# A change to a kernel

A Trainium2 kernel in Tile for eight cores. Each change is traced through the code before it is run; then its result is given, and at the end why.

## The inputs

From the reference program:

~~~python
D_MODEL = 1024
BATCH = 1
SEQ = 1024
DEPTH = 1
CHUNK = 64
D_MIX = D_MODEL
SB_HEADS = 8
SB_HEAD_DIM = 64
D_SB = SB_HEADS * SB_HEAD_DIM
CONV_GROUPS = 8
D_CONV = D_MIX - D_SB
CONV_WIDTH = 3
Q_BLOCK = 128
D_IN_PROJ = 3 * D_SB + 3 * D_CONV
PEER_HEADS = 8
N_KEYS = 128
N_EXPERTS = N_KEYS * N_KEYS
D_KEY = 256
D_HALF = D_KEY // 2
TOPK_HALF = 16
TOPK = 16
TOKEN_BLOCK = 128
EPS = 1e-6
kernel_name = "hymba_stickbreak_shortconv_peer_block"
_drawn_inputs = setup_float32
def setup_float32(seed: int = 0) -> dict:
    key = jax.random.key(0)
    ks = jax.random.split(key, 16)
    f32 = jnp.float32
    def gain(k, n):
        return (1.0 + 0.02 * jax.random.normal(k, (DEPTH, n))).astype(f32)
    return {
        "x": jax.random.normal(ks[0], (BATCH, SEQ, D_MODEL), f32),
        "norm1_g": gain(ks[1], D_MODEL),
        "w_in": jax.random.normal(ks[2], (DEPTH, D_MODEL, D_IN_PROJ), f32) * D_MODEL ** -0.5,
        "q_norm_g": gain(ks[3], SB_HEAD_DIM),
        "k_norm_g": gain(ks[4], SB_HEAD_DIM),
        "conv_w": jax.random.normal(ks[5], (DEPTH, CONV_WIDTH, D_CONV), f32) * CONV_WIDTH ** -0.5,
        "sb_out_g": gain(ks[6], D_SB),
        "conv_out_g": gain(ks[7], D_CONV),
        "w_out": jax.random.normal(ks[8], (DEPTH, D_MIX, D_MODEL), f32) * D_MIX ** -0.5,
        "norm2_g": gain(ks[9], D_MODEL),
        "peer_w_q": jax.random.normal(ks[10], (DEPTH, D_MODEL, PEER_HEADS * D_KEY), f32) * D_MODEL ** -0.5,
        "peer_sub_keys": jax.random.normal(ks[11], (DEPTH, 2, N_KEYS, D_HALF), f32) * D_HALF ** -0.5,
        "peer_u": jax.random.normal(ks[12], (DEPTH, N_EXPERTS, D_MODEL), f32) * D_MODEL ** -0.5,
        "peer_v": jax.random.normal(ks[13], (DEPTH, N_EXPERTS, D_MODEL), f32) * 0.5,
    }
def setup_float32(seed=0):
    import zlib
    import numpy as np
    out = dict(_drawn_inputs(seed))
    spreads = {}
    factors = {'q_norm_g': 11.161,
     'k_norm_g': 15.521,
     'conv_out_g': 2.81,
     'sb_out_g': 5.178,
     'norm2_g': 3.55}
    for name, (base, spread) in spreads.items():
        noise = np.random.default_rng([zlib.crc32(name.encode()), seed]).standard_normal(out[name].shape)
        drawn = base * np.exp(spread * noise) if base else spread * noise
        out[name] = __import__('jax').numpy.asarray(drawn.astype(out[name].dtype))
    for name, factor in factors.items():
        out[name] = (out[name] * factor).astype(out[name].dtype)
    return out
def setup_inputs():
    return {k: jnp.asarray(v).astype(jnp.bfloat16) for k, v in setup_float32(0).items()}
~~~

## The kernel

This version passes the check below.

~~~python
from concourse import mybir, bass
AF = mybir.ActivationFunctionType
OP = mybir.AluOpType
AX = mybir.AxisListType
BF = mybir.dt.bfloat16
F16 = mybir.dt.float16
F32 = mybir.dt.float32
I32 = mybir.dt.int32
GROUPS = [list(range(8))]
EPS = 1e-6
KB = 1024
NH = 2
TH = 512
TO = 64
BIG = 1.0e30
def input_shard_spec():
    cores = ("core_a", "core_b", "hbm")
    return {"peer_u": (None, cores, None), "peer_v": (None, cores, None)}
def kernel(tc, ins, outs):
    nc = tc.nc
    pid = nc.sync.partition_id()
    pida = nc.scalar.partition_id()
    x = ins["x"][0]
    out = outs[0][0]
    E = mybir.EngineType
    big_cm = tc.sbuf_pool(name="big", bufs=1)
    nrm_cm = tc.sbuf_pool(name="nrm", bufs=1)
    ps_cm = tc.psum_pool(name="ps", bufs=8)
    with big_cm as big, nrm_cm as nrm, ps_cm as psp:
        def bt(shape, dt, off, name):
            return big.tile(shape, dt, name=name, offset=off)
        turn = {}
        def rt(shape, dt, offs, name):
            turn[name] = turn.get(name, -1) + 1
            return bt(shape, dt, offs[turn[name] % len(offs)], name)
        def ps(shape=(128, 512), dt=F32, name="b", tag="b"):
            return psp.tile(list(shape), dt, name=name, tag=tag, bufs=3 if tag == "u" else 5)
        def bcast(dst, src, **kw):
            with tc.collective(replica_groups=GROUPS, shared_outs=[dst], sems=1) as cc:
                (r,) = cc.sems
                inc = cc.remote_dma_broadcast_einops(dst, src, remote_sem=r, **kw)
                cc.wait_inc(r, inc, acquire=[dst])
        g1t = nrm.tile([8, 128], BF, name="g1t")
        nc.scalar.dma_start(out=g1t[:], in_=ins["norm1_g"][0].rearrange("(a p) -> a p", p=128))
        xT = bt([128, 8, 1024], BF, 112 * KB, "xT")
        wraw = bt([128, 8, 6, 64], BF, 144 * KB, "wraw")
        wi = ins["w_in"][0].rearrange("(a p) (g c) -> p a g c", p=128, g=6)
        for d in range(8):
            nc.scalar.dma_start(out=wraw[:, d], in_=wi[:, d, :, bass.ds(pida * 64, 64)])
            nc.sync.dma_start_transpose(out=xT[:, d, :], in_=x[:, d * 128:(d + 1) * 128])
        gt = nrm.tile([28, 128], BF, name="gt")
        nc.vector.memset(gt[:], 0.0)
        nc.sync.dma_start(out=gt[16:17, 0:64], in_=ins["q_norm_g"][:, :])
        nc.sync.dma_start(out=gt[17:18, 0:64], in_=ins["k_norm_g"][:, :])
        nc.sync.dma_start(out=gt[17:20, 64:128], in_=ins["conv_w"][0][:, bass.ds(pid * 64, 64)])
        kT = nrm.tile([128, 2, 128], BF, name="keysT")
        for j in range(2):
            nc.sync.dma_start_transpose(out=kT[:, j, :], in_=ins["peer_sub_keys"][0, j])
        UT = [bt([128, 8, 1024], BF, 16 * KB * e, f"UT{e}") for e in range(2)]
        def load_u(e, d):
            nc.sync.dma_start_transpose(out=UT[e][:, d, :],
                                        in_=ins["peer_u"][0][e * 1024:(e + 1) * 1024, d * 128:(d + 1) * 128])
        wout = bt([128, 8, 1024], BF, 32 * KB, "wout")
        for r in range(8):
            load_u(0, r)
            if r == 0:
                nc.sync.dma_start(out=gt[0:8, :], in_=ins["norm2_g"][0].rearrange("(a p) -> a p", p=128))
                nc.sync.dma_start(out=gt[8:16, 0:64], in_=ins["sb_out_g"][0].rearrange("(a p) -> a p", p=64))
                nc.sync.dma_start(out=gt[8:16, 64:128], in_=ins["conv_out_g"][0].rearrange("(a p) -> a p", p=64))
            if r % 2 == 1:
                for half in range(2):
                    nc.sync.dma_start(out=wout[half * 64:half * 64 + 64, r - 1:r + 1],
                                      in_=ins["w_out"][0][half * 512 + (r - 1) * 64:half * 512 + (r + 1) * 64, :].rearrange("(r p) d -> p r d", p=64))
        xoT = []
        for h in range(NH):
            t = bt([128, 8, TO], BF, (144 + h) * KB, f"xoT{h}")
            nc.sync.dma_start(out=t[:], in_=xT[:, :, bass.ds(pid * TO + h * TH, TO)])
            xoT.append(t)
        wq = nrm.tile([128, 8, 256], BF, name="wq")
        ones = nrm.tile([128, 128], BF, name="ones")
        nc.vector.memset(ones[:], 1.0)
        blk = nrm.tile([128, 128], BF, name="blk")
        nc.vector.memset(blk[:], 0.0)
        nc.vector.memset(blk[0:64, 0:64], 1.0)
        nc.vector.memset(blk[64:128, 64:128], 1.0)
        idb = nrm.tile([128, 128], BF, name="idb")
        nc.gpsimd.affine_select(out=idb[:], in_=ones[:], pattern=[[1, 128]], base=0,
                                channel_multiplier=-1, compare_op=OP.is_equal, fill=0.0)
        tri = nrm.tile([128, 128], BF, name="tri")
        nc.gpsimd.affine_select(out=tri[:], in_=ones[:], pattern=[[-1, 128]], base=0,
                                channel_multiplier=1, compare_op=OP.is_gt, fill=0.0)
        hid = nrm.tile([128, 128], BF, name="hid")
        nc.gpsimd.tensor_tensor(hid[:], tri[:], idb[:], op=OP.add)
        nc.gpsimd.tensor_scalar(hid[:], hid[:], -BIG, None, op0=OP.mult)
        idf = nrm.tile([128, 128], F32, name="idf")
        nc.gpsimd.tensor_copy(idf[:], idb[:])
        iot = nrm.tile([128, 128], I32, name="iot")
        nc.gpsimd.iota(iot[:], pattern=[[1, 128]], base=0, channel_multiplier=0)
        iotc = nrm.tile([128, 50], I32, name="iotc")
        segs = []
        off = 0
        for a in range(8):
            nb = 16 // (a + 1)
            segs.append((a, off, nb))
            nc.gpsimd.iota(iotc[:, off:off + nb], pattern=[[1, nb]], base=a * 16, channel_multiplier=0)
            off += nb
        nc.gpsimd.iota(iotc[:, off:off + 8], pattern=[[16, 8]], base=8 * 16, channel_multiplier=0)
        tail_off = off
        iotm = nrm.tile([128, 128, 16], BF, name="iotm")
        nc.gpsimd.tensor_copy(iotm[:], iot[:].unsqueeze(2).to_broadcast([128, 128, 16]))
        sel = nrm.tile([128, 4, 128], BF, name="sel")
        nc.gpsimd.memset(sel[:], 0.0)
        def fill_sel():
            nc.vector.tensor_reduce(out=sel[:, 0, 0:16], in_=idb[:].rearrange("p (r i) -> p i r", i=16), axis=AX.X, op=OP.max)
            for m in range(1, 4):
                nc.vector.tensor_copy(sel[:, m, 32 * m:32 * m + 16], sel[:, 0, 0:16])
        epsc = nrm.tile([128, 1], F32, name="epsc")
        nc.vector.memset(epsc[:], EPS)
        pre = nrm.tile([128, 1], F32, name="pre")
        nc.scalar.activation(pre[:], epsc[:], AF.Sqrt)
        warm = ps(name="warm", tag="u")
        for _ in range(9):
            nc.tensor.matmul(warm[:], ones[:], ones[:, 0:1].to_broadcast([128, 512]), start=True, stop=True)
        g1p = ps([128, 8], BF, "g1p", "u")
        nc.tensor.transpose(g1p[:], g1t[:], idb[0:8, 0:8])
        g1c = nrm.tile([128, 8], F32, name="g1c")
        nc.vector.tensor_copy(g1c[:], g1p[:])
        N2 = [slice(0, 512), slice(512, 1024)]
        pj = [[ps(name=f"pj{g}{n}", tag="b" if n == 0 else "u") for n in range(2)] for g in range(3)]
        pcs = ps([128, 2, 4, 4], F32, name="pc")
        pc = [pcs[:, 0], pcs[:, 1]]
        wg = [bt([128, 384], F16, (96 + d) * KB, f"wg{d}") for d in range(8)]
        sq = [bt([128, 1024], BF, (160 + 2 * d) * KB, f"sq{d}") for d in range(8)]
        for d in range(8):
            with tc.high_priority():
                nc.vector.tensor_scalar(wg[d][:], wraw[:, d].rearrange("p g c -> p (g c)"), g1c[:, d:d + 1], None, op0=OP.mult)
            nc.vector.tensor_tensor(sq[d][:], xT[:, d, :], xT[:, d, :], op=OP.mult)
            if d % 2 == 1:
                nc.vector.tensor_tensor(sq[d][:], sq[d][:], sq[d - 1][:], op=OP.add)
        for n in range(2):
            for d in range(8):
                for g in range(3):
                    nc.tensor.matmul(pj[g][n][:], wg[d][:, g * 128:(g + 1) * 128], xT[:, d, N2[n]],
                                     start=(d == 0), stop=(d == 7))
            for j in range(4):
                for d in range(1, 8, 2):
                    c = n * 512 + j * 128
                    nc.tensor.matmul(pc[n][:, j, 0:1], sq[d][:, c:c + 128], ones[:, 0:1], start=(d == 1), stop=(d == 7))
        gp = ps([128, 28], BF, "gp")
        nc.tensor.transpose(gp[:], gt[:], idb[0:28, 0:28])
        gc = nrm.tile([128, 28], F32, name="gc")
        nc.vector.tensor_copy(gc[:], gp[:])
        gqk = nrm.tile([128, 1], F32, name="gqk")
        nc.vector.scalar_tensor_tensor(gqk[0:64], gc[0:64, 16:17], 8.0, gc[0:64, 17:18], op0=OP.mult, op1=OP.mult)
        H = slice(64, 128)
        L = slice(0, 64)
        f = []
        for n in range(2):
            o4 = 48 * KB + 8 * KB * n
            f.append(dict(
                sqk=bt([128, 512], BF, (182 + n) * KB, f"sqk{n}"),
                rr=nrm.tile([128, 3, 4], F32, name=f"rr{n}"),
                rk=nrm.tile([128, 4], F32, name=f"rk{n}"),
                wide=bt([128, 4, 2, 64], F32, o4, f"wide{n}"),
                qf=bt([64, 512], F32, o4 + 2 * KB, f"qf{n}"),
                iv=bt([64, 512], F32, o4 + 4 * KB, f"iv{n}"),
                iv2=bt([64, 512], F32, o4 + 6 * KB, f"ivq{n}"),
                q=bt([64, 512], F16, (176 + n) * KB, f"qT{n}"),
                k=bt([64, 512], F16, (178 + n) * KB, f"kN{n}"),
                vx=bt([128, 512], BF, (180 + n) * KB, f"vx{n}"),
                bc=bt([128, 512], BF, (150 + n) * KB, f"bc{n}"),
                v=bt([128, 4, 64], BF, 116 * KB + 512 * n, f"vs{n}"),
                u0=bt([128, 512], F32, 160 * KB + 8 * KB * n, f"u0{n}"),
                u=bt([128, 514], F32, 162 * KB + 8 * KB * n, f"uu{n}"),
                y=bt([128, 512], F32, 164 * KB + 8 * KB * n + 512, f"y{n}"),
                mixed=bt([128, TH], BF, (114 + n) * KB, f"mixed{n}")))
        mixed = [f[n]["mixed"] for n in range(2)]
        def squares(n):
            t = f[n]
            nc.scalar.activation(t["sqk"][:], pj[0][n][:], AF.Square)
            for j in range(4):
                nc.tensor.matmul(pc[n][:, j, 1:3], t["sqk"][:, j * 128:(j + 1) * 128], blk[:, 0:128:64], start=True, stop=True)
            nc.scalar.copy(t["vx"][:], pj[1][n][:])
            nc.vector.tensor_copy(t["k"][:], pj[0][n][H])
        def norms(n):
            t = f[n]
            rr = t["rr"]
            nc.vector.tensor_scalar(rr[:, 0], pc[n][:, :, 0], 1.0 / 1024, EPS, op0=OP.mult, op1=OP.add)
            for i in (1, 2):
                nc.vector.scalar_tensor_tensor(rr[:, i], rr[:, 0], 64 * EPS, pc[n][:, :, i], op0=OP.mult, op1=OP.add)
            if n == 0:
                nc.scalar.activation(rr[:], rr[:], AF.Sqrt)
                nc.vector.reciprocal(rr[:], rr[:])
            else:
                m = nrm.tile([128, 3, 4], F32, name="nt")
                a = nrm.tile([128, 3, 4], F32, name="na")
                nc.vector.tensor_copy(m[:], rr[:])
                nc.vector.tensor_scalar(a[:].bitcast(I32), m[:].bitcast(I32), 1, None, op0=OP.logical_shift_right)
                nc.vector.tensor_scalar(rr[:].bitcast(I32), a[:].bitcast(I32), -1.0, float(0x5F375A86), op0=OP.mult, op1=OP.add)
                for _ in range(3):
                    nc.vector.tensor_tensor(a[:], rr[:], rr[:], op=OP.mult)
                    nc.vector.scalar_tensor_tensor(a[:], a[:], -0.5, m[:], op0=OP.mult, op1=OP.mult)
                    nc.vector.scalar_tensor_tensor(rr[:], a[:], 1.5, rr[:], op0=OP.add, op1=OP.mult)
            wide = t["wide"]
            nc.vector.tensor_copy(wide[:], rr[:, 0:2].rearrange("p i j -> p j i").unsqueeze(3).to_broadcast([128, 4, 2, 64]))
            nc.vector.tensor_scalar(t["rk"][:], rr[:, 2], -1.0, None, op0=OP.mult)
            row = ps(name="row")
            for j in range(4):
                nc.tensor.matmul(row[:, j * 128:(j + 1) * 128], wide[:, j].rearrange("p i c -> p (i c)"), idf[:], start=True, stop=True)
            nc.scalar.activation(t["qf"][:], pj[0][n][L], AF.Identity, scale=gqk[L])
            nc.vector.tensor_tensor(t["q"][:], t["qf"][:], row[H], op=OP.mult)
            nc.scalar.copy(t["bc"][:], pj[2][n][:])
            vp = ps([128, 4, 64], BF, "vp")
            for j in range(4):
                nc.tensor.transpose(vp[:, j, :], t["vx"][L, j * 128:(j + 1) * 128], idb[0:64, 0:64])
            nc.scalar.copy(t["iv"][:], row[L])
            nc.scalar.activation(t["iv2"][:], row[L], AF.Square)
            nc.vector.tensor_tensor(t["v"][:], vp[:], rr[:, 0].unsqueeze(2).to_broadcast([128, 4, 64]), op=OP.mult)
        def conv_a(n):
            t = f[n]
            u = t["u"]
            nc.vector.tensor_tensor(t["u0"][H], t["vx"][H], t["bc"][H], op=OP.mult)
            nc.vector.tensor_tensor(u[H, 2:514], t["u0"][H], t["iv2"][:], op=OP.mult)
            if n == 0:
                nc.gpsimd.memset(u[H, 0:2], 0.0)
            else:
                nc.gpsimd.tensor_copy(u[H, 0:2], f[0]["u"][H, 512:514])
            nc.scalar.activation(t["y"][H], u[H, 2:514], AF.Identity, scale=gc[H, 19:20])
            nc.vector.tensor_tensor(t["u0"][H], t["bc"][L], t["iv"][:], op=OP.mult)
        def conv_b(n):
            t = f[n]
            u, y = t["u"], t["y"]
            nc.vector.scalar_tensor_tensor(y[H], u[H, 1:513], gc[H, 18:19], y[H], op0=OP.mult, op1=OP.add)
            nc.vector.scalar_tensor_tensor(y[H], u[H, 0:512], gc[H, 17:18], y[H], op0=OP.mult, op1=OP.add)
            nc.vector.tensor_tensor(t["mixed"][H, :], y[H], t["u0"][H], op=OP.mult)
        l2 = [bt([128, 512], F32, (96 + 2 * j) * KB, f"l2{j}") for j in range(8)]
        def attention(q, between=None):
            nj = 4 * q + 4
            S = None
            cols = {}
            for g in range(nj - 4, -1, -4):
                zs = {}
                for j in range(g + 3, g - 1, -1):
                    c0 = max(0, 128 * j - 512 * q)
                    N = 512 - c0
                    cols[j] = (c0, N)
                    diag = j >= 4 * q
                    z = ps(name="z")
                    nc.tensor.matmul(z[:, :N], f[j // 4]["k"][:, (j % 4) * 128:(j % 4) * 128 + 128], f[q]["q"][:, c0:512],
                                     start=True, stop=not diag)
                    if diag:
                        nc.tensor.matmul(z[:, 0:128], idb[:], hid[:], start=False, stop=True)
                    zs[j] = z
                for j in range(g + 3, g - 1, -1):
                    c0, N = cols[j]
                    z = zs[j]
                    sp = rt([128, 512], F16, [128 * KB, 129 * KB, 118 * KB, 119 * KB], "sp")
                    nc.scalar.activation(sp[:, c0:512], z[:, :N], AF.Softplus, scale=f[j // 4]["rr"][:, 2, j % 4:j % 4 + 1])
                    nc.scalar.activation(l2[j][:, :N], z[:, :N], AF.Softplus, scale=f[j // 4]["rk"][:, j % 4:j % 4 + 1])
                    C = ps(name="C")
                    nc.tensor.matmul(C[:, :N], tri[:], sp[:, c0:512], start=True, stop=(S is None))
                    if S is not None:
                        nc.tensor.matmul(C[:, c0p - c0:N], ones[:], S[:, c0p:512], start=False, stop=True)
                    if j > 0:
                        S2 = rt([128, 512], BF, [131 * KB, 132 * KB, 133 * KB], "S")
                        if S is None:
                            nc.vector.tensor_copy(S2[:, c0:512], sp[:, c0:512])
                        else:
                            if c0p > c0:
                                nc.vector.tensor_copy(S2[:, c0:c0p], sp[:, c0:c0p])
                            nc.vector.tensor_tensor(S2[:, c0p:512], sp[:, c0p:512], S[:, c0p:512], op=OP.add)
                        S = S2
                        c0p = c0
                    nc.vector.tensor_tensor(l2[j][:, :N], l2[j][:, :N], C[:, :N], op=OP.add)
                    if between and j == 2:
                        between()
            o = ps(name="o")
            for j in range(nj):
                c0, N = cols[j]
                a = rt([128, 512], BF, [134 * KB, 135 * KB, 130 * KB], "a")
                nc.scalar.activation(a[:, c0:512], l2[j][:, :N], AF.Exp, scale=-1.0)
                nc.tensor.matmul(o[0:64, c0:512], f[j // 4]["v"][:, j % 4, :], a[:, c0:512], start=(j == 0), stop=(j == nj - 1))
            return o
        def attend(q, o):
            nc.vector.tensor_copy(mixed[q][0:64, :], o[0:64, :])
        gob = nrm.tile([128, 8, TO], BF, name="gob")
        nc.gpsimd.tensor_copy(gob[:], gc[:, 8:16].unsqueeze(2).to_broadcast([128, 8, TO]))
        h2T = [bt([128, 8, 8, TO], BF, (64 + 8 * h) * KB, f"h2T{h}") for h in range(NH)]
        x1n = [bt([128, 1024], F32, (176 + 4 * h) * KB, f"x1n{h}") for h in range(NH)]
        x1q = bt([128, 8, 4, 32], F32, 184 * KB, "x1p")
        nc.gpsimd.memset(x1q[:], 0.0)
        x1p = [x1q, x1q]
        def post(h, while_out=None):
            t = "u" if h == 0 else "b"
            mr = bt([128, 8, TO], BF, 137 * KB, "mr")
            bcast(mr[:], mixed[h][:].rearrange("p (s t) -> p s t", s=8), rearrange="R p S t -> S p R t")
            msq = bt([128, 8, TO], BF, 138 * KB, "msq")
            nc.vector.tensor_tensor(msq[:], mr[:], mr[:], op=OP.mult)
            mp = ps(name="mp", tag=t)
            for r in range(8):
                nc.tensor.matmul(mp[:, :TO], blk[:], msq[:, r, :], start=(r == 0), stop=(r == 7))
            mg = bt([128, 8, TO], F16, 139 * KB, "mg")
            nc.vector.tensor_tensor(mg[:], mr[:], gob[:], op=OP.mult)
            im = nrm.tile([128, TO], F32, name="im")
            nc.scalar.activation(im[:], mp[:, :TO], AF.Sqrt, scale=1.0 / 512, bias=epsc[:])
            nc.vector.reciprocal(im[:], im[:])
            mn = bt([128, 8, TO], F16, 136 * KB, "mn")
            nc.vector.tensor_tensor(mn[:], mg[:], im[:].unsqueeze(1).to_broadcast([128, 8, TO]), op=OP.mult)
            xp = ps([128, 8, TO], F32, name="xp", tag=t)
            for d in range(8):
                for r in range(8):
                    nc.tensor.matmul(xp[:, d, :], wout[:, r, d * 128:(d + 1) * 128], mn[:, r, :], start=(r == 0), stop=(r == 7))
            if while_out:
                while_out()
            x1 = bt([128, 8, TO], F32, 140 * KB, "x1")
            nc.vector.tensor_tensor(x1[:], xp[:], xoT[h][:], op=OP.add)
            xs = bt([128, 8, TO], BF, 142 * KB, "xs")
            nc.vector.tensor_tensor(xs[:], x1[:], x1[:], op=OP.mult)
            np_ = ps(name="np", tag=t)
            for d in range(8):
                nc.tensor.matmul(np_[:, :TO], ones[:], xs[:, d, :], start=(d == 0), stop=(d == 7))
            xg = bt([128, 8, TO], F32, 112 * KB, "xg")
            nc.vector.tensor_tensor(xg[:], x1[:], gc[:, 0:8].unsqueeze(2).to_broadcast([128, 8, TO]), op=OP.mult)
            iv2 = nrm.tile([128, TO], F32, name="iv2")
            nc.scalar.activation(iv2[:], np_[:, :TO], AF.Sqrt, scale=1.0 / 1024, bias=epsc[:])
            nc.vector.reciprocal(iv2[:], iv2[:])
            ho = bt([128, 8, TO], BF, 143 * KB, "ho")
            nc.vector.tensor_tensor(ho[:], xg[:], iv2[:].unsqueeze(1).to_broadcast([128, 8, TO]), op=OP.mult)
            nc.gpsimd.tensor_copy(x1p[h][:, :, :, 0:16], x1[:].rearrange("p d (m i) -> p d m i", m=4))
            bcast(h2T[h][:], ho[:], repeat="R p a t -> S p R a t")
        def x1_natural(h):
            for n in range(2):
                xt = ps([128, 4, 128], F32, name="xt")
                for d in range(4):
                    nc.tensor.transpose(xt[:, d, :], x1p[h][:, n * 4 + d].rearrange("p m i -> p (m i)"), idf[:])
                nc.scalar.copy(x1n[h][:, N2[n]], xt[:].rearrange("p a b -> p (a b)"))
        prs = [None] * NH
        def router(h):
            qT = bt([128, 2, 512], F16, 144 * KB, "qT")
            enc = bt([128, 4, 2, 128], I32, 146 * KB, "enc")
            cand = bt([128, 4, 50], F32, 150 * KB, "cand")
            ra = bt([128, 4, 16, 16], BF, 151 * KB, "ra")
            rb = bt([128, 4, 16, 16], F32, 153 * KB, "rb")
            tmp = bt([128, 2, 128], F32, 157 * KB, "tmp")
            for m in range(2):
                qp = ps(name="qp")
                for d in range(8):
                    nc.tensor.matmul(qp[:], wq[:, d, m * 128:(m + 1) * 128], h2T[h][:, :, d, :], start=(d == 0), stop=(d == 7))
                nc.scalar.copy(qT[:, m, :], qp[:])
            vv = nrm.tile([128, 4, 2, 16], F32, name="vv")
            for t in range(4):
                spx = ps([128, 2, 128], F32, "spx")
                for j in range(2):
                    nc.tensor.matmul(spx[:, j, :], qT[:, j, t * 128:(t + 1) * 128], kT[:, j, :], start=True, stop=True)
                nc.vector.scalar_tensor_tensor(enc[:, t], spx[:].bitcast(I32), -128,
                                               iot[:].unsqueeze(1).to_broadcast([128, 2, 128]),
                                               op0=OP.bitwise_and, op1=OP.bitwise_or)
                for j in range(2):
                    ev = enc[:, t, j, :].bitcast(F32)
                    nc.vector.max(vv[:, t, j, 0:8], ev)
                    nc.vector.match_replace(tmp[:, j, :], vv[:, t, j, 0:8], ev, -3.0e38)
                    nc.vector.max(vv[:, t, j, 8:16], tmp[:, j, :])
            ii = nrm.tile([128, 4, 2, 16], I32, name="ii")
            nc.vector.tensor_scalar(ii[:], vv[:].bitcast(I32), 127, None, op0=OP.bitwise_and)
            ib = nrm.tile([128, 4, 2, 16], BF, name="ib")
            nc.vector.tensor_copy(ib[:], ii[:])
            for a, o, nb in segs:
                nc.vector.tensor_tensor(cand[:, :, o:o + nb], vv[:, :, 0, a:a + 1].to_broadcast([128, 4, nb]),
                                        vv[:, :, 1, 0:nb], op=OP.add)
            nc.vector.tensor_tensor(cand[:, :, tail_off:tail_off + 8], vv[:, :, 0, 8:16],
                                    vv[:, :, 1, 0:1].to_broadcast([128, 4, 8]), op=OP.add)
            ci = cand[:].bitcast(I32)
            nc.vector.scalar_tensor_tensor(ci, ci, -256, iotc[:].unsqueeze(1).to_broadcast([128, 4, 50]),
                                           op0=OP.bitwise_and, op1=OP.bitwise_or)
            top = nrm.tile([128, 4, 16], F32, name="top")
            for t in range(4):
                nc.vector.max(top[:, t, 0:8], cand[:, t, :])
                nc.vector.match_replace(tmp[:, 0, 0:50], top[:, t, 0:8], cand[:, t, :], -3.0e38)
                nc.vector.max(top[:, t, 8:16], tmp[:, 0, 0:50])
            pk = nrm.tile([128, 3, 4, 16], F32, name="pk")
            pos = nrm.tile([128, 4, 16], I32, name="pos")
            posb = nrm.tile([128, 4, 16], BF, name="posb")
            for j in range(2):
                if j == 0:
                    nc.vector.tensor_scalar(pos[:], top[:].bitcast(I32), 240, 4, op0=OP.bitwise_and, op1=OP.logical_shift_right)
                else:
                    nc.vector.tensor_scalar(pos[:], top[:].bitcast(I32), 15, None, op0=OP.bitwise_and)
                nc.vector.tensor_copy(posb[:], pos[:])
                for t in range(4):
                    nc.vector.tensor_tensor(ra[:, t], posb[:, t].unsqueeze(1).to_broadcast([128, 16, 16]),
                                            iotm[:, 0:16, :], op=OP.is_equal)
                    nc.vector.tensor_tensor(rb[:, t], ra[:, t], ib[:, t, j, :].unsqueeze(2).to_broadcast([128, 16, 16]), op=OP.mult)
                    nc.vector.tensor_reduce(out=pk[:, j, t, :], in_=rb[:, t].rearrange("p a k -> p k a"), axis=AX.X, op=OP.add)
            ex = nrm.tile([128, 4, 16], F32, name="ex")
            sm = nrm.tile([128, 4], F32, name="sm")
            nc.vector.tensor_tensor(ex[:], top[:], top[:, :, 0:1].to_broadcast([128, 4, 16]), op=OP.subtract)
            nc.scalar.activation(ex[:], ex[:], AF.Exp)
            nc.vector.tensor_reduce(out=sm[:], in_=ex[:], axis=AX.X, op=OP.add)
            nc.vector.reciprocal(sm[:], sm[:])
            nc.vector.tensor_tensor(pk[:, 2], ex[:], sm[:].unsqueeze(2).to_broadcast([128, 4, 16]), op=OP.mult)
            pkb = nrm.tile([128, 3, 4, 16], BF, name="pkb")
            nc.vector.tensor_copy(pkb[:], pk[:])
            pr = bt([16, 8, 3, TO], BF, 146 * KB, "prsend")
            for j in range(3):
                pp = ps([16, 512], BF, "pp")
                for t in range(4):
                    nc.tensor.transpose(pp[:, t * 128:(t + 1) * 128], pkb[:, j, t, :], idb[:])
                nc.scalar.copy(pr[:, :, j, :], pp[:].rearrange("k (s t) -> k s t", s=8))
            pb = nrm.tile([128, 3, TO], BF, name="pb", bufs=2)
            bcast(pb[:], pr[:], rearrange="R k S j t -> S (R k) j t")
            return pb
        Gr = [bt([128, 8, 16, TO], BF, (128 + 16 * h) * KB, f"Gr{h}") for h in range(NH)]
        def gates(h, pb):
            Gs = bt([128, 8, 16, TO], BF, 112 * KB, "Gs")
            gv = Gs[:].rearrange("p c i t -> p t (c i)")
            for c in range(TO // 16):
                ts = slice(c * 16, c * 16 + 16)
                A = bt([128, 128, 16], BF, (160 + 8 * (c % 2)) * KB, "ohA")
                B = bt([128, 128, 16], BF, (164 + 8 * (c % 2)) * KB, "ohB")
                nc.vector.tensor_tensor(A[:], iotm[:], pb[:, 0, ts].unsqueeze(1).to_broadcast([128, 128, 16]), op=OP.is_equal)
                nc.vector.tensor_tensor(B[:], iotm[:], pb[:, 1, ts].unsqueeze(1).to_broadcast([128, 128, 16]), op=OP.is_equal)
                nc.vector.tensor_tensor(B[:], B[:], pb[:, 2, ts].unsqueeze(1).to_broadcast([128, 128, 16]), op=OP.mult)
                for t4 in range(4):
                    g = ps([128, 4, 128], F32, "g")
                    for i in range(4):
                        t = t4 * 4 + i
                        nc.tensor.matmul(g[:, i, :], B[:, :, t], A[:, :, t], start=True, stop=True)
                    nc.scalar.copy(gv[:, c * 16 + t4 * 4:c * 16 + t4 * 4 + 4, :], g[:])
            bcast(Gr[h][:], Gs[:], rearrange="R p S i t -> S p R i t")
        W = [[bt([128, TH], BF, (80 + 16 * h + i) * KB, f"W{h}_{i}") for i in range(16)] for h in range(NH)]
        def up(h):
            for i in range(16):
                u = ps(name="u", tag="u")
                for d in range(8):
                    nc.tensor.matmul(u[:], UT[i // 8][:, d, (i % 8) * 128:(i % 8 + 1) * 128],
                                     h2T[h][:, :, d, :].rearrange("p r (m t) -> p m r t", t=16), start=(d == 0), stop=(d == 7))
                nc.scalar.activation(W[h][i][:], u[:], AF.Gelu)
        def weigh(h):
            for i in range(16):
                wv = W[h][i][:].rearrange("p (m r t) -> p m r t", m=4, r=8)
                nc.vector.tensor_tensor(wv, wv, Gr[h][:, :, i, :].rearrange("p r (m t) -> p m r t", t=16), op=OP.mult)
        def part_tile(h, m):
            return bt([128, 1024], BF, (64 + 2 * m) * KB, f"part{h}{m}")
        def down(h, m, V, part):
            for n in range(2):
                yp = ps(name=f"yp{n}", tag="u")
                for i in range(16):
                    nc.tensor.matmul(yp[:], W[h][i][:, m * 128:(m + 1) * 128], V[i // 4][:, i % 4, N2[n]],
                                     start=(i == 0), stop=(i == 15))
                if n == 0:
                    nc.scalar.copy(part[:, N2[n]], yp[:])
                else:
                    nc.vector.tensor_copy(part[:, N2[n]], yp[:])
        def total(h, m, rcv, fin):
            q = slice(32 * m, 32 * m + 16)
            for n in range(2):
                fp = ps(name="fp")
                nc.tensor.matmul(fp[:], sel[:, m, :], rcv[:, N2[n]], start=True, stop=True)
                nc.vector.tensor_tensor(fin[q, N2[n]], fp[q, :], x1n[h][q, N2[n]], op=OP.add)
        def store(h, m, fall):
            q = slice(32 * m, 32 * m + 16)
            nc.sync.dma_start(out=out[h * TH:(h + 1) * TH, :].rearrange("(r k p) d -> p k r d", p=16, k=4)[:, m], in_=fall[q])
        def second():
            norms(1)
            conv_a(1)
            conv_b(1)
        with tc.manual_schedule(engines={E.Activation, E.DVE}):
            squares(0)
            norms(0)
            o0 = attention(0, lambda: conv_a(0))
            conv_b(0)
            attend(0, o0)
            squares(1)
            post(0, second)
        nc.sync.dma_start(out=wq[:], in_=ins["peer_w_q"][0].rearrange("(a p) c -> p a c", p=128)[:, :, bass.ds(pid * 256, 256)])
        for d in range(8):
            load_u(1, d)
        o1 = attention(1)
        attend(1, o1)
        x1_natural(0)
        post(1)
        x1_natural(1)
        V = [bt([128, 4, 1024], BF, (32 + 8 * q) * KB, f"V{q}") for q in range(4)]
        vsrc = ins["peer_v"][0].rearrange("(g p) d -> p g d", p=128)
        for q in range(4):
            nc.sync.dma_start(out=V[q][:], in_=vsrc[:, q * 4:q * 4 + 4])
        fill_sel()
        pb0 = router(0)
        gates(0, pb0)
        up(0)
        pb1 = router(1)
        gates(1, pb1)
        up(1)
        weigh(0)
        weigh(1)
        part0 = bt([128, 4, 1024], BF, 64 * KB, "part0")
        rcv0 = bt([128, 4, 1024], BF, 72 * KB, "rcv0")
        for m in range(4):
            down(0, m, V, part0[:, m])
        bcast(rcv0[:], part0[:], rearrange="R (S i) m d -> S (R i) m d")
        fin0 = bt([128, 1024], BF, 16 * KB, "fin0")
        fall0 = bt([128, 8, 1024], BF, 0, "fall0")
        parts = [bt([128, 1024], BF, (18 + 2 * m) * KB, f"part1{m}") for m in range(4)]
        rcvs = [bt([128, 1024], BF, (112 + 2 * m) * KB, f"rcv1{m}") for m in range(4)]
        fins = [bt([128, 1024], BF, (120 + 2 * m) * KB, f"fin1{m}") for m in range(4)]
        fall1 = bt([128, 8, 1024], BF, 144 * KB, "fall1")
        def finish(m):
            q = slice(32 * m, 32 * m + 16)
            total(1, m, rcvs[m], fins[m])
            bcast(fall1[q], fins[m][q], repeat="R p d -> S p R d")
            store(1, m, fall1)
        for m in range(4):
            down(1, m, V, parts[m])
            bcast(rcvs[m][:], parts[m][:], rearrange="R (S i) d -> S (R i) d")
            if m == 0:
                for n in range(2):
                    fp = ps(name="fp")
                    for k in range(4):
                        nc.tensor.matmul(fp[:], sel[:, k, :], rcv0[:, k, N2[n]], start=(k == 0), stop=(k == 3))
                    nc.vector.tensor_tensor(fin0[:, N2[n]], fp[:], x1n[0][:, N2[n]], op=OP.add)
                bcast(fall0[:], fin0[:], repeat="R p d -> S p R d")
                for k in range(4):
                    store(0, k, fall0)
            else:
                finish(m - 1)
        finish(3)
~~~

## The check

Each version is built for the chip and then run in the instruction-level simulator with its race detector on. The run must end, and the outputs must be finite and agree with the reference within bounds. A version can fail by a data race, a semaphore race, a deadlock, NaN or inf, wrong values, a read of memory that it has not written, or a refusal by the build. The simulator fills memory that was never written with NaN and refuses most reads of bytes that still belong to an earlier tile. Tile gives a tile its slot at its first write; tiles of one tag take their slots in the order in which the code first writes them, while other ready work may be reordered; a deadlock over slots is found when the kernel is built.

## Change 1, to the kernel above

~~~diff
--- before.py
+++ after.py
@@ -119,39 +119,43 @@
         pre = nrm.tile([128, 1], F32, name="pre")
         nc.scalar.activation(pre[:], epsc[:], AF.Sqrt)
         warm = ps(name="warm", tag="u")
-        for _ in range(9):
-            nc.tensor.matmul(warm[:], ones[:], ones[:, 0:1].to_broadcast([128, 512]), start=True, stop=True)
-        g1p = ps([128, 8], BF, "g1p", "u")
-        nc.tensor.transpose(g1p[:], g1t[:], idb[0:8, 0:8])
-        g1c = nrm.tile([128, 8], F32, name="g1c")
-        nc.vector.tensor_copy(g1c[:], g1p[:])
         N2 = [slice(0, 512), slice(512, 1024)]
         pj = [[ps(name=f"pj{g}{n}", tag="b" if n == 0 else "u") for n in range(2)] for g in range(3)]
         pcs = ps([128, 2, 4, 4], F32, name="pc")
         pc = [pcs[:, 0], pcs[:, 1]]
         wg = [bt([128, 384], F16, (96 + d) * KB, f"wg{d}") for d in range(8)]
         sq = [bt([128, 1024], BF, (160 + 2 * d) * KB, f"sq{d}") for d in range(8)]
-        for d in range(8):
-            with tc.high_priority():
-                nc.vector.tensor_scalar(wg[d][:], wraw[:, d].rearrange("p g c -> p (g c)"), g1c[:, d:d + 1], None, op0=OP.mult)
-            nc.vector.tensor_tensor(sq[d][:], xT[:, d, :], xT[:, d, :], op=OP.mult)
-            if d % 2 == 1:
-                nc.vector.tensor_tensor(sq[d][:], sq[d][:], sq[d - 1][:], op=OP.add)
-        for n in range(2):
-            for d in range(8):
-                for g in range(3):
-                    nc.tensor.matmul(pj[g][n][:], wg[d][:, g * 128:(g + 1) * 128], xT[:, d, N2[n]],
-                                     start=(d == 0), stop=(d == 7))
+        g1c = nrm.tile([128, 8], F32, name="g1c")
+        gc = nrm.tile([128, 28], F32, name="gc")
+        gqk = nrm.tile([128, 1], F32, name="gqk")
+        def project(n, d):
+            for g in range(3):
+                nc.tensor.matmul(pj[g][n][:], wg[d][:, g * 128:(g + 1) * 128], xT[:, d, N2[n]],
+                                 start=(d == 0), stop=(d == 7))
+        def column_squares(n):
             for j in range(4):
                 for d in range(1, 8, 2):
                     c = n * 512 + j * 128
                     nc.tensor.matmul(pc[n][:, j, 0:1], sq[d][:, c:c + 128], ones[:, 0:1], start=(d == 1), stop=(d == 7))
-        gp = ps([128, 28], BF, "gp")
-        nc.tensor.transpose(gp[:], gt[:], idb[0:28, 0:28])
-        gc = nrm.tile([128, 28], F32, name="gc")
-        nc.vector.tensor_copy(gc[:], gp[:])
-        gqk = nrm.tile([128, 1], F32, name="gqk")
-        nc.vector.scalar_tensor_tensor(gqk[0:64], gc[0:64, 16:17], 8.0, gc[0:64, 17:18], op0=OP.mult, op1=OP.mult)
+        def load_phase():
+            for _ in range(6):
+                nc.tensor.matmul(warm[:], ones[:], ones[:, 0:1].to_broadcast([128, 512]), start=True, stop=True)
+            g1p = ps([128, 8], BF, "g1p", "b")
+            nc.tensor.transpose(g1p[:], g1t[:], idb[0:8, 0:8])
+            nc.vector.tensor_copy(g1c[:], g1p[:])
+            for d in range(8):
+                nc.vector.tensor_scalar(wg[d][:], wraw[:, d].rearrange("p g c -> p (g c)"), g1c[:, d:d + 1], None, op0=OP.mult)
+                nc.vector.tensor_tensor(sq[d][:], xT[:, d, :], xT[:, d, :], op=OP.mult)
+                if d % 2 == 1:
+                    nc.vector.tensor_tensor(sq[d][:], sq[d][:], sq[d - 1][:], op=OP.add)
+                project(0, d)
+                if 1 <= d <= 5:
+                    project(1, d - 1)
+            column_squares(0)
+            gp = ps([128, 28], BF, "gp")
+            nc.tensor.transpose(gp[:], gt[:], idb[0:28, 0:28])
+            nc.vector.tensor_copy(gc[:], gp[:])
+            nc.vector.scalar_tensor_tensor(gqk[0:64], gc[0:64, 16:17], 8.0, gc[0:64, 17:18], op0=OP.mult, op1=OP.mult)
         H = slice(64, 128)
         L = slice(0, 64)
         f = []
@@ -180,7 +184,7 @@
             nc.scalar.activation(t["sqk"][:], pj[0][n][:], AF.Square)
             for j in range(4):
                 nc.tensor.matmul(pc[n][:, j, 1:3], t["sqk"][:, j * 128:(j + 1) * 128], blk[:, 0:128:64], start=True, stop=True)
-            nc.scalar.copy(t["vx"][:], pj[1][n][:])
+            nc.scalar.activation(t["qf"][:], pj[0][n][L], AF.Identity, scale=gqk[L])
             nc.vector.tensor_copy(t["k"][:], pj[0][n][H])
         def norms(n):
             t = f[n]
@@ -188,45 +192,41 @@
             nc.vector.tensor_scalar(rr[:, 0], pc[n][:, :, 0], 1.0 / 1024, EPS, op0=OP.mult, op1=OP.add)
             for i in (1, 2):
                 nc.vector.scalar_tensor_tensor(rr[:, i], rr[:, 0], 64 * EPS, pc[n][:, :, i], op0=OP.mult, op1=OP.add)
+            nc.scalar.activation(rr[:], rr[:], AF.Sqrt)
+            nc.vector.reciprocal(rr[:], rr[:])
             if n == 0:
-                nc.scalar.activation(rr[:], rr[:], AF.Sqrt)
-                nc.vector.reciprocal(rr[:], rr[:])
-            else:
-                m = nrm.tile([128, 3, 4], F32, name="nt")
-                a = nrm.tile([128, 3, 4], F32, name="na")
-                nc.vector.tensor_copy(m[:], rr[:])
-                nc.vector.tensor_scalar(a[:].bitcast(I32), m[:].bitcast(I32), 1, None, op0=OP.logical_shift_right)
-                nc.vector.tensor_scalar(rr[:].bitcast(I32), a[:].bitcast(I32), -1.0, float(0x5F375A86), op0=OP.mult, op1=OP.add)
-                for _ in range(3):
-                    nc.vector.tensor_tensor(a[:], rr[:], rr[:], op=OP.mult)
-                    nc.vector.scalar_tensor_tensor(a[:], a[:], -0.5, m[:], op0=OP.mult, op1=OP.mult)
-                    nc.vector.scalar_tensor_tensor(rr[:], a[:], 1.5, rr[:], op0=OP.add, op1=OP.mult)
+                nc.scalar.activation(pre[:], epsc[:], AF.Softplus)
+            nc.scalar.copy(t["vx"][:], pj[1][n][:])
+            nc.scalar.copy(t["bc"][:], pj[2][n][:])
             wide = t["wide"]
             nc.vector.tensor_copy(wide[:], rr[:, 0:2].rearrange("p i j -> p j i").unsqueeze(3).to_broadcast([128, 4, 2, 64]))
             nc.vector.tensor_scalar(t["rk"][:], rr[:, 2], -1.0, None, op0=OP.mult)
+        def scaled(n):
+            t = f[n]
+            wide = t["wide"]
             row = ps(name="row")
             for j in range(4):
                 nc.tensor.matmul(row[:, j * 128:(j + 1) * 128], wide[:, j].rearrange("p i c -> p (i c)"), idf[:], start=True, stop=True)
-            nc.scalar.activation(t["qf"][:], pj[0][n][L], AF.Identity, scale=gqk[L])
             nc.vector.tensor_tensor(t["q"][:], t["qf"][:], row[H], op=OP.mult)
-            nc.scalar.copy(t["bc"][:], pj[2][n][:])
             vp = ps([128, 4, 64], BF, "vp")
             for j in range(4):
                 nc.tensor.transpose(vp[:, j, :], t["vx"][L, j * 128:(j + 1) * 128], idb[0:64, 0:64])
             nc.scalar.copy(t["iv"][:], row[L])
             nc.scalar.activation(t["iv2"][:], row[L], AF.Square)
-            nc.vector.tensor_tensor(t["v"][:], vp[:], rr[:, 0].unsqueeze(2).to_broadcast([128, 4, 64]), op=OP.mult)
+            nc.vector.tensor_tensor(t["u0"][H], t["vx"][H], t["bc"][H], op=OP.mult)
+            nc.vector.tensor_tensor(t["v"][:], vp[:], t["rr"][:, 0].unsqueeze(2).to_broadcast([128, 4, 64]), op=OP.mult)
         def conv_a(n):
             t = f[n]
             u = t["u"]
-            nc.vector.tensor_tensor(t["u0"][H], t["vx"][H], t["bc"][H], op=OP.mult)
             nc.vector.tensor_tensor(u[H, 2:514], t["u0"][H], t["iv2"][:], op=OP.mult)
             if n == 0:
                 nc.gpsimd.memset(u[H, 0:2], 0.0)
             else:
                 nc.gpsimd.tensor_copy(u[H, 0:2], f[0]["u"][H, 512:514])
-            nc.scalar.activation(t["y"][H], u[H, 2:514], AF.Identity, scale=gc[H, 19:20])
             nc.vector.tensor_tensor(t["u0"][H], t["bc"][L], t["iv"][:], op=OP.mult)
+        def conv_tap(n):
+            t = f[n]
+            nc.scalar.activation(t["y"][H], t["u"][H, 2:514], AF.Identity, scale=gc[H, 19:20])
         def conv_b(n):
             t = f[n]
             u, y = t["u"], t["y"]
@@ -234,7 +234,7 @@
             nc.vector.scalar_tensor_tensor(y[H], u[H, 0:512], gc[H, 17:18], y[H], op0=OP.mult, op1=OP.add)
             nc.vector.tensor_tensor(t["mixed"][H, :], y[H], t["u0"][H], op=OP.mult)
         l2 = [bt([128, 512], F32, (96 + 2 * j) * KB, f"l2{j}") for j in range(8)]
-        def attention(q, between=None):
+        def attention(q, fill=lambda: None, before_exp=lambda: None):
             nj = 4 * q + 4
             S = None
             cols = {}
@@ -251,6 +251,7 @@
                     if diag:
                         nc.tensor.matmul(z[:, 0:128], idb[:], hid[:], start=False, stop=True)
                     zs[j] = z
+                    fill()
                 for j in range(g + 3, g - 1, -1):
                     c0, N = cols[j]
                     z = zs[j]
@@ -272,14 +273,20 @@
                         S = S2
                         c0p = c0
                     nc.vector.tensor_tensor(l2[j][:, :N], l2[j][:, :N], C[:, :N], op=OP.add)
-                    if between and j == 2:
-                        between()
+            before_exp()
             o = ps(name="o")
-            for j in range(nj):
+            aa = {}
+            for j in range(nj - 1, -1, -1) if q == 0 else range(nj):
                 c0, N = cols[j]
-                a = rt([128, 512], BF, [134 * KB, 135 * KB, 130 * KB], "a")
+                a = rt([128, 512], BF, [134 * KB, 135 * KB, 130 * KB, 120 * KB], "a")
                 nc.scalar.activation(a[:, c0:512], l2[j][:, :N], AF.Exp, scale=-1.0)
-                nc.tensor.matmul(o[0:64, c0:512], f[j // 4]["v"][:, j % 4, :], a[:, c0:512], start=(j == 0), stop=(j == nj - 1))
+                aa[j] = a
+                if q == 1:
+                    nc.tensor.matmul(o[0:64, c0:512], f[j // 4]["v"][:, j % 4, :], a[:, c0:512], start=(j == 0), stop=(j == nj - 1))
+            if q == 0:
+                for j in range(nj):
+                    c0, N = cols[j]
+                    nc.tensor.matmul(o[0:64, c0:512], f[0]["v"][:, j, :], aa[j][:, c0:512], start=(j == 0), stop=(j == nj - 1))
             return o
         def attend(q, o):
             nc.vector.tensor_copy(mixed[q][0:64, :], o[0:64, :])
@@ -460,23 +467,39 @@
         def store(h, m, fall):
             q = slice(32 * m, 32 * m + 16)
             nc.sync.dma_start(out=out[h * TH:(h + 1) * TH, :].rearrange("(r k p) d -> p k r d", p=16, k=4)[:, m], in_=fall[q])
-        def second():
-            norms(1)
-            conv_a(1)
-            conv_b(1)
-        with tc.manual_schedule(engines={E.Activation, E.DVE}):
+        rest = [(1, d, g) for d in range(5, 8) for g in range(3)]
+        def project_rest(k):
+            for _ in range(min(k, len(rest))):
+                n, d, g = rest.pop(0)
+                nc.tensor.matmul(pj[g][n][:], wg[d][:, g * 128:(g + 1) * 128], xT[:, d, N2[n]], start=(d == 0), stop=(d == 7))
+        with tc.manual_schedule(engines={E.Activation, E.DVE, E.PE}):
+            load_phase()
             squares(0)
+            project_rest(2)
             norms(0)
-            o0 = attention(0, lambda: conv_a(0))
-            conv_b(0)
+            project_rest(3)
+            scaled(0)
+            project_rest(1)
+            conv_a(0)
+            def before_exp():
+                project_rest(9)
+                column_squares(1)
+                conv_tap(0)
+                conv_b(0)
+            o0 = attention(0, lambda: None, before_exp)
             attend(0, o0)
             squares(1)
-            post(0, second)
+            post(0, lambda: norms(1))
         nc.sync.dma_start(out=wq[:], in_=ins["peer_w_q"][0].rearrange("(a p) c -> p a c", p=128)[:, :, bass.ds(pid * 256, 256)])
         for d in range(8):
             load_u(1, d)
-        o1 = attention(1)
-        attend(1, o1)
+        with tc.manual_schedule(engines={E.Activation}):
+            scaled(1)
+            conv_a(1)
+            conv_tap(1)
+            conv_b(1)
+            o1 = attention(1)
+            attend(1, o1)
         x1_natural(0)
         post(1)
         x1_natural(1)
~~~

### Trace

1. The hunks in the diff's order.
 - Hunk 1 wraps warm-up, `wg`/`sq` work, projections and column sums into `load_phase()`. `g1p` moves from tag "u" to "b". For n=1 only d=0..4 is projected there. `column_squares(1)` is left out.
 - Hunk 2 moves `qf` into `squares`, in place of the `vx` copy.
 - Hunk 3 uses Sqrt plus reciprocal for both n, adds a Softplus write of `pre`, moves `vx` into `norms` and `bc` earlier in it, and splits off `scaled` and `conv_tap`.
 - Hunks 4 to 6 give `attention` the parameters `fill` and `before_exp`, a fourth slot at 120 KB for `a`, and a new loop order for q=0.
 - Hunk 7 adds `rest`/`project_rest`, puts `E.PE` into the manual schedule, and puts a second manual schedule around `scaled(1)` to `attend(1, o1)`.

2. Do the split projections still cover every d? In `load_phase`, d=1 runs `project(1, 0)`, d=3 runs `project(1, 2)` and d=5 runs `project(1, 4)`. `rest` holds d=5, 6, 7 times three g, nine entries. The calls pop 2, 3 and 1, which finishes d=5 and d=6; `project_rest(9)` pops the last three, all d=7. Each (g, n=1) has `start` at d=0 and `stop` at d=7, in its own 2 KiB bank. The sums are complete.

3. Does the "b" tag, with 5 slots, still turn over in the load phase? First writes are `g1p`, `pj00`, `pj10`, `pj20`, `pcs`, then `gp`. `gp` needs `g1p`'s slot, free once `nc.vector.tensor_copy(g1c[:], g1p[:])` is done, which precedes every `wg` write. Tag "u" takes `warm`, `pj01`, `pj11`, `pj21` on 3 slots; `warm` has no reader and ends before `pj21`. No cycle here.

4. Does the shared `pcs` bank lose sums? Each column group runs d=1, 3, 5, 7 to its end before another `start=True` in that bank. The Trainium skill's PSUM page says `first_mm` clears bits and not data, so finished columns keep their values. The values stand.

5. Which reads moved later, and do the bytes they read now get a new owner first? `before_exp` holds the d=7 entries of `project_rest(9)` and `column_squares(1)`. They read `xT`, `wg[7]` and `sq[1]`, `sq[3]`, `sq[5]`, `sq[7]`. These tiles sit at fixed offsets.
 - `xT` is 8*1024*2 bytes = 16 KB at 112 to 128 KB.
 - `wg[7]` is 768 bytes from 103 KB.
 - `sq[1]` is at 162 to 164 KB, `sq[3]` at 166 to 168 KB.

6. Who writes into those ranges before `before_exp`? Taking the manual code order after `load_phase`:
 - `squares(0)`: `sqk` 182 KB, `qf` 50 KB, `k` 178 KB. None overlaps.
 - `norms(0)`: `vx` 180 KB, `bc` 150 KB (`wraw` ends at 150 KB), `wide` 48 KB. None overlaps.
 - `scaled(0)`: `q` 176 KB, `iv` 52 KB, `iv2` 54 KB, `u0` 160 KB (over `sq[0]`, whose last reader is the add into `sq[1]`). Then `nc.vector.tensor_tensor(t["v"][:], ...)` writes `v=bt([128, 4, 64], BF, 116 * KB + 512 * n, ...)`, 512 bytes at 116 KB, inside `xT`.
 
 So `v` is first written while `xT` still has readers ahead of it: the d=6, g=2 matmul of `project_rest(1)` and three matmuls of d=7 with `xT[:, 7, N2[1]]`.

7. Can `v` take its bytes anyway? Tile gives a tile its slot at its first write, and the place is fixed at 116 KB, so `xT` has to be released. Its release depends on all its accessors, including the three d=7 matmuls. Only 512 bytes overlap, but the release is of the whole tile. Thus DVE stops at `v` until `project_rest(9)` has finished on PE.

8. Can PE reach `project_rest(9)` without DVE going on? Both engines are in `manual_schedule(engines={E.Activation, E.DVE, E.PE})`, so each keeps the written order. PE after `scaled(0)` runs one rest matmul, then attention 0.
 - The z matmuls need `q` and `k`, which DVE wrote before `v`. Slots in "b": `pcs` stays for n=1 and `vp` stays because its reader is the blocked `v`. Three others become free with `row`, `pj10`, `pj20` gone, so three z tiles fit and the fourth (j=0) waits for a slot.
 - All four z are written ahead of the first Softplus in code order. Softplus on j=3 can run on ACT for z3 and might free one slot, so take the later dependence as the firm one.
 - C for j=2 contains `nc.tensor.matmul(C[:, c0p - c0:N], ones[:], S[:, c0p:512], ...)`. `S` comes from `nc.vector.tensor_copy(S2[:, c0:512], sp[:, c0:512])`, a DVE instruction after `v`.
 
 PE therefore stands at C for j=2 at the latest; `before_exp()` is called after the whole j loop. DVE waits on PE and PE on DVE.

9. Would removing that one overlap free it? `conv_a(0)` next writes `u`, 514*4 = 2056 bytes from 162 KB, over `sq[1]`. `column_squares(1)` still reads `sq[1]` in `before_exp`. That is the same cycle: DVE at `u`, PE at C for j=2. On ACT, `l2[3]` lies at 102 to 104 KB and covers `wg[7]` at 103 KB, whose d=7, n=1 reads are also in `before_exp`. ACT stops at the second Softplus of j=3, so `sp` for j=2 never appears and PE stops at C for j=2 again. `sp` itself uses 118 and 119 KB at j=1 and j=0, also inside `xT`. The cycle has several independent closings.

10. In the former order, were these readers ahead? All `pj` matmuls for n=1 and all `pc[1]` column sums stood in code before `squares(0)`, and PE was not under manual order, so PE could issue them before anything depended on `v`. The moved reads are what creates the cycle.

11. Remaining places, briefly. `gqk` is written on DVE in `load_phase` before `squares(0)` reads it on ACT. `pre` is rewritten by Softplus with no reader. `a`'s extra place at 120 KB also lies inside `xT`, but comes after `before_exp`. For q=0, `aa` keeps four `a` tiles in four distinct places (134, 135, 130, 120 KB), so none is overwritten before its matmul. The n=1 `scaled` follows `norms(1)` in code.

12. Could the result be a race or a foreign read instead? That would need `v` or `u` to be placed over a live `xT` or `sq[1]`; the allocation holds the first write until release, so the wait is met first. The cycle is independent of timing, since all three engines keep written order there. Slot deadlocks are found when the kernel is built. The forecast is a deadlock, first at `v` over `xT`, with `u` over `sq[1]` and `l2[3]` over `wg[7]` behind it.

Verdict before the run: it deadlocks (chance of passing: 3 in 100).

### Result

The version deadlocked.

~~~text
concourse.bass_interp.DeadlockException: Deadlock detected!
Tile uu0_237 (needed by I-435, InstMemset from kernel.py::223) is waiting for a slot of tag 'offset=165888 bytes=2080 bufs=1 align_bytes=32' of pool 'big' (bufs=1); live tiles on the bytes of that tag's free slots: sq1_214.
Tile vs0_235 (needed by I-432, InstTensorTensor from kernel.py::217) is waiting for a slot of tag 'offset=118784 bytes=512 bufs=1 align_bytes=32' of pool 'big' (bufs=1); live tiles on the bytes of that tag's free slots: xT_109.
Tile l23_259 (needed by I-451, InstActivation from kernel.py::260) is waiting for a slot of tag 'offset=104448 bytes=2048 bufs=1 align_bytes=32' of pool 'big' (bufs=1); live tiles on the bytes of that tag's free slots: wg7_212.
Tile z_446 (needed by I-447, InstMatmult from kernel.py::249) is waiting for a slot of tag 'b' of pool 'ps' (bufs=5); all of that tag's slots are held by pc_204, vp_424, z_437, z_440, z_443.
Tile V0_941 (needed by I-945, InstDMACopy from kernel.py::509) is waiting for a slot of tag 'offset=32768 bytes=8192 bufs=1 align_bytes=32' of pool 'big' (bufs=1); live tiles on the bytes of that tag's free slots: wout_137.
Tile V1_942 (needed by I-946, InstDMACopy from kernel.py::509) is waiting for a slot of tag 'offset=40960 bytes=8192 bufs=1 align_bytes=32' of pool 'big' (bufs=1); live tiles on the bytes of that tag's free slots: wout_137.
Tile V2_943 (needed by I-947, InstDMACopy from kernel.py::509) is waiting for a slot of tag 'offset=49152 bytes=8192 bufs=1 align_bytes=32' of pool 'big' (bufs=1); live tiles on the bytes of that tag's free slots: iv0_229, ivq0_230.
If the tiles on a line above must be live at the same time, raise bufs= for their tag or give some of them another tag.
If tiles on the same bytes must be live at the same time, give one of them other bytes, for example with offset= or a larger ring window.
[cut]
~~~

## Trying a fix

Steps 6 to 9 found this fault: the message's `vs0` over `xT`, `uu0` over `sq1` and `l23` over `wg7`. The fourth `z` waits behind `vp`, held by blocked `v`. All remaining n=1 readers must precede `scaled(0)`; moving tiles individually would leave other overlaps.

~~~diff
--- before.py
+++ after.py
@@ -478,11 +478,9 @@
             project_rest(2)
             norms(0)
-            project_rest(3)
+            project_rest(9)
+            column_squares(1)
             scaled(0)
-            project_rest(1)
             conv_a(0)
             def before_exp():
-                project_rest(9)
-                column_squares(1)
                 conv_tap(0)
                 conv_b(0)
~~~

Two entries run after `squares(0)` and seven after `norms(0)`, all nine before `v`, `u` and `l2[3]`. `column_squares(1)` shares the bank that `norms(0)` reads, but those reads come earlier and need no later PE work. `pcs` leaves four "b" slots for the z tiles once `row` and `vp` finish. The remaining risk is a hidden fault in `post(0)`, where `pj11` and `pj21` leave one "u" slot for `mp` and then `xp`; that count suffices. Chance of passing: 86 in 100.

The patched version read memory that it had not written, or went out of bounds.

~~~text
concourse.bass_interp.WorkerFailure: Worker process crashed during simulation: 1 (exit code 1), 2 (exit code 1), 3 (exit code 1), 4 (exit code 1), 5 (exit code 1), 6 (exit code 1), 7 (exit code 1), 8 (exit code 1)
Worker 1 raised RuntimeError: Attempt to read data for sbuf tensor gc_222 (id: 46) accessed memory that's uninitialized
(The other workers' errors are in this exception's `raised`, and on stderr.)
~~~

### A second try, on top of the first

The build's deadlock is gone, so the first cause held; another fault that it hid now shows. Worker 1 reports an uninitialized read of `gc_222`. The change moved `nc.vector.tensor_copy(gc[:], gp[:])` into `load_phase()`, which is called only inside the manual schedule. The line `nc.gpsimd.tensor_copy(gob[:], gc[:, 8:16]...)` still stands above that call, so in program order it reads `gc` before any write, and no dependence makes it wait for the later copy. It is the only read of `gc` issued before the call; those in `load_phase`, `conv_tap`, `conv_b` and `post` follow it. `g1c` and `gqk` are read only after their writes. The repair must issue the `gob` copy after `load_phase()` and before `post(0)`. Moving just that copy keeps the reordered load phase.

~~~diff
--- before.py
+++ after.py
@@ -292,5 +292,4 @@
             nc.vector.tensor_copy(mixed[q][0:64, :], o[0:64, :])
         gob = nrm.tile([128, 8, TO], BF, name="gob")
-        nc.gpsimd.tensor_copy(gob[:], gc[:, 8:16].unsqueeze(2).to_broadcast([128, 8, TO]))
         h2T = [bt([128, 8, 8, TO], BF, (64 + 8 * h) * KB, f"h2T{h}") for h in range(NH)]
         x1n = [bt([128, 1024], F32, (176 + 4 * h) * KB, f"x1n{h}") for h in range(NH)]
@@ -475,4 +474,5 @@
         with tc.manual_schedule(engines={E.Activation, E.DVE, E.PE}):
             load_phase()
+            nc.gpsimd.tensor_copy(gob[:], gc[:, 8:16].unsqueeze(2).to_broadcast([128, 8, TO]))
             squares(0)
             project_rest(2)
~~~

With the copy issued after `load_phase()`, its read of `gc` depends on the write and waits for it, and `mg` in `post` reads a filled `gob`. Pool is not among the manual engines, and `gob` keeps its own tile in `nrm`, so no slot changes and no new cycle appears. The build already passed with the first repair. What remains is a fault later in the run that the crash hid, such as a race or wrong values. Chance of passing: 89 in 100.

The patched version passed the check.

The last run confirms both repairs together for the check; it was not made on a chip. The patch cures both faults: the moved reads come ahead of the tiles that need their bytes, and `gob` copies a written `gc`. It gives up the PE work in `before_exp` and after `scaled(0)`. "must precede `scaled(0)`" is too strong: PE could also run those reads between its `vp` transposes and the z matmuls. The second try's "must issue the `gob` copy after `load_phase()`" is too strong as well: what the read needs is that the write of `gc` is issued before it, wherever the two stand. No other place needs mending.

## Why change 1 failed

Two rules decide the case. The first is in the check's text and the message: a tile takes its bytes at its first write, and only once the earlier tile there is released. In the passing kernel the same overlaps stood, but all the n=1 matmuls that read `xT`, `wg` or `sq` were written before `squares(0)`, and PE was not under manual order.

The second shows in the run after the first try: a read waits only for writes that stand before it in the order in which the code issues them. A function's body is issued where it is called, not where it is defined. The `gc` copy had stood above the `gob` copy, until the change put it into `load_phase()`.

On a chip. The build stops while the instructions are being ordered, so no program exists and nothing reaches a chip.

The trace in hindsight. Steps 5 to 9 decided it, with the three overlaps that the build reported.

Step 8 is false in "might free one slot": z of j=3 is also read by the `l2[3]` Softplus, which is blocked, so PE stops at the fourth z. Step 9 is false in "PE stops at C for j=2 again": with `v` blocked it is the fourth z; with `v` free, `pcs` and four z fill five slots and PE stops at C for j=3.

Step 11 misses the `gob` copy, which the deadlock hid until the first try. The result settles the doubt of step 12: deadlock at build. The patched version passed with the tiles left at their offsets.

To carry over. When reads are moved later on an engine that keeps the written order, list the tiles they still read and find the first writes of later tiles on the same bytes. Check that nothing ahead of the moved reads on their engine waits for one of those first writes, or for work that an engine can only do after it. When writes move into a function, check that every reader of what they write is issued after those writes.
